# A change to a kernel

A Trainium2 kernel in raw Bass. Each change is traced through the code before it is run; then its result is given, and at the end why.

## The inputs

From the reference program:

~~~python
D_MODEL = 1024
BATCH = 1
SEQ = 256
DEPTH = 1
MIX_WIDTH = D_MODEL
POOL_WIDTH = MIX_WIDTH // 2
POOL_WINDOWS = (2, 4, 8, 16)
N_POOL_GROUPS = len(POOL_WINDOWS)
POOL_GROUP_WIDTH = POOL_WIDTH // N_POOL_GROUPS
ATTN_WIDTH = MIX_WIDTH - POOL_WIDTH
HEAD_DIM = 64
N_HEADS = ATTN_WIDTH // HEAD_DIM
IN_WIDTH = POOL_WIDTH + 3 * ATTN_WIDTH + N_HEADS
D_FF = 4 * D_MODEL
BLOCK_Q = 128
LN_EPS = 1e-5
NEG_INF = -1e30
ALPHA = float((2.0 * DEPTH) ** 0.25)
BETA = float((8.0 * DEPTH) ** -0.25)
DEPTH_2 = 2
N_MIXERS = 4
EPS = 1e-6
D_FF_2 = 2816
REL_BUCKETS = 32
REL_MAX_DIST = 2048
REL_HEADS = 8
A_HEADS = 8
A_HEAD_DIM = D_MODEL // A_HEADS
IDX_HEADS = 8
IDX_DIM = 64
TOPK_MAX = 256
Q_BLOCK = 128
A_SPLITS = (D_MODEL, 2 * D_MODEL, 3 * D_MODEL,
            3 * D_MODEL + IDX_HEADS * IDX_DIM,
            3 * D_MODEL + IDX_HEADS * IDX_DIM + IDX_DIM)
A_IN = 3 * D_MODEL + IDX_HEADS * IDX_DIM + IDX_DIM + IDX_HEADS
B_CHUNK = 128
B_HALF = 3 * D_MODEL
B_GROUPS = 8
def setup_inputs(seed=0):
    out = dict(first_inputs(seed))
    for name, value in second_inputs(seed + 1).items():
        if name != "x":
            out[name + "_2"] = value
    return out
def setup_inputs(seed=0):
    import zlib
    import numpy as np
    out = dict(_drawn_inputs(seed))
    spreads = {}
    factors = {'b_b_in_2': 3.995, 'b_ln_g_2': 3.398, 'b_ln_b_2': 8.0, 'b_b_sp_2': 3.303}
    for name, (base, spread) in spreads.items():
        noise = np.random.default_rng([zlib.crc32(name.encode()), seed]).standard_normal(out[name].shape)
        drawn = base * np.exp(spread * noise) if base else spread * noise
        out[name] = __import__('jax').numpy.asarray(drawn.astype(out[name].dtype))
    for name, factor in factors.items():
        out[name] = (out[name] * factor).astype(out[name].dtype)
    return out
~~~

## The kernel

This version passes the check below. Parts that the changes do not touch are left out, as marked.

~~~python
from collections import namedtuple
from contextlib import ExitStack
import numpy as np
import concourse.bass as bass
from concourse import mybir
F32 = mybir.dt.float32
F32R = mybir.dt.float32r
ACT = mybir.ActivationFunctionType
ALU = mybir.AluOpType
AX_X = mybir.AxisListType.X
P = 128
SEQ = 256
TT = SEQ // P
D = 1024
KD = D // P
N = 512
SLAB = 2048
RAW = 3
RING = 6
VW = 1024
VRING = 2
WIDTH = 512
HEADS = 8
DH1, DH2 = 64, 128
# ... lines 25 to 36 left out
FIRST_GATE = 12
def column_slabs(w, cols):
    part = w[:, cols].reshape(2, 4, P, N)
# ... lines 40 to 46 left out
def fused_slabs(up, down, width, chunks, cols):
    rows = row_slabs(down).reshape(chunks, width // 256, P, SLAB)
# ... lines 49 to 57 left out
    def upto(self, end):
        while self.next < min(end, self.total):
            self.one(self.next)
            self.next += 1
def spread(ap, dims):
    return bass.AP(tensor=ap.tensor, offset=ap.offset, ap=[ap.ap[0]] + dims)
Fused = namedtuple("Fused", "chunks tiles rows s lead start up down gated")
Unit = namedtuple("Unit", "kind m i last to factor wait")
def fused_shape(first, end, chunks, tiles):
    rows = tiles // 2
# ... lines 68 to 74 left out
def build(nc, dr):
    with ExitStack() as ctx:
        def sb(name, shape, dt=F32):
            return ctx.enter_context(nc.sbuf_tensor(name, shape, dt))
        def also(name, shape, words):
            return nc.alloc_sbuf_tensor_at(name, shape, F32, offset=nc.sbuf_base - 4 * words)
        def sem(name):
            return ctx.enter_context(nc.semaphore(name))
        def stage(name, signals, first=0, count=0):
            return namedtuple(name, "first end " + signals)(
                first, first + count, *[sem(f"{name}_{s}") for s in signals.split()])
# ... lines 86 to 88 left out
        vec = sb("vec", [P, VRING, VW])
        h = sb("h", [P, TT, D])
        xt = sb("xt", [P, 2, KD, SEQ], F32R)
# ... lines 92 to 94 left out
        htf = also("htf", [P, 2048], 2048)
        rb = sb("rb", [P, SEQ])
        bspb = sb("bspb", [P, 8, P])
        reg = sb("reg", [P, 7168])
        idr = sb("idr", [P, P], F32R)
        idf = sb("idf", [P, P])
        causal = sb("causal", [P, P])
        st = sb("st", [P, 264])
        acc = ctx.enter_context(nc.psum_tensor("acc", [P, 4, N], F32))
        mm = ctx.enter_context(nc.psum_tensor("mm", [P, 2, N], F32))
        tp = ctx.enter_context(nc.psum_tensor("tp", [P, 2, N], F32))
        SQ, RSTD, VAR, MV, BN, WI, PSC, BF, LRSTD = 0, 2, 4, 6, 10, 82, 106, 110, 166
        GAIN, BU = 192, 240
        CQ, MX, NEG, RS, REC, HALF, TOP = 112, 128, 132, 168, 148, 152, 156
        U1, V1, QT1, KT1, CF, NCF, GZ, GE = 0, 1024, 2048, 3072, 4096, 4352, 4608, 4864
# ... lines 110 to 114 left out
        vec_loaded = [sem(f"vec_loaded{i}") for i in range(VRING)]
        hi_done, lo_done, slab_used = sem("hi_done"), sem("lo_done"), sem("slab_used")
        const_loaded, half_set, idr_ready = sem("const_loaded"), sem("half_set"), sem("idr_ready")
# ... lines 118 to 128 left out
        PROJ = "unit_ready evac"
        ATT = ("sc_ready bias_ready p_ready tp_ready pt_ready pv_ready att_ready "
# ... lines 131 to 141 left out
            return Norm(order, 4 * i, TT * max(i - 1, 0), max(i - 1, 0), gain, split_to, *norm_sems)
        at = [0]
        def slabs(n):
# ... lines 145 to 152 stand in the diff
        mlp = stage("mlp", "unit_ready crossed evac hid_ready hi_ready ht_ready acc_ready", **slabs(4 * (DFF1 // 512)))
        l1 = stage("l1", LAYER)
        ffa = stage("ffa", FUSED, **slabs(3 * (DFF2 // 256)))
        a_in = stage("a_in", PROJ, **slabs(15))
        idx = stage("idx", "rel_ready relu_ready rel_used wi_copied wi_turned")
        att2 = stage("att2", ATT)
# ... lines 159 to 169 left out
        n0, n1, n2, n3, n4, n5, n6, n7 = (norm_stage(i, order, end) for i, (order, end) in enumerate((
# ... lines 171 to 187 left out
        IN_UNITS = unit_list(w_in, [("tokens", V1, N, None), ("wide", 0, 0, None), ("turned", QT1, N, DH1 ** -0.5),
# ... lines 189 to 195 left out
        GATE_UNIT = 2
        QI_UNIT = 4
        INDEX_AFTER = {4: 0, 5: 1, 8: 2, 9: 3}
        SELECT_AFTER = {6: (0, 0), 7: (0, 1), 9: (1, 0), 10: (1, 1)}
# ... lines 200 to 209 stand in the diff
            return ap.rearrange("p (i n) -> p i n", i=4)
        def place_of(g):
            return N * g if GROUPS[g][0] == 0 else 0
        def key_blocks(g):
            return sum(t + 1 for t, _ in GROUPS[:g])
        def xn_tile(t):
            return hid[:, :] if t == 0 else reg[:, 0:D]
        def acc_done(eng, src, ready, last):
            if last:
                eng.wait_ge(slab_used, src.end)
            else:
                eng.wait_ge(src.acc_ready, ready)
        def unit_done(eng, stg, f, c, i):
            if i == 0:
                eng.wait_ge(stg.unit_ready, c + 1)
# ... lines 225 to 272 left out
        def _(pq):
            def load_vec(v, free, count):
                if free is not None:
                    pq.wait_ge(free, count)
                src = dr["vectors"][v]
                pq.dma_start(vec[:, v % VRING, :],
                             bass.AP(tensor=src.tensor, offset=src.offset, ap=[[0, P], [1, VW]]))\
                  .then_inc(vec_loaded[v % VRING], 16)
            steps = [0]
            def power(n, value, eps, t, ready, base=0, to=LRSTD):
                pq.wait_ge(ready, base + t + 1)
                steps[0] += 1
                nc.gpsimd.tensor_scalar(st[:, VAR + t:VAR + t + 1], st[:, value:value + 1], eps, None,
                                        ALU.add).then_inc(pool_step, 1)
# ... lines 287 to 293 left out
            pq.dma_start(idf[:, :], dr["identity"]).then_inc(const_loaded, 16)
            pq.dma_start(causal[:, :], dr["causal"]).then_inc(const_loaded, 16)
            for place, name in ((reg[0:BUCKETS, BUCK:BUCK + DISTS], "buckets"),
# ... lines 297 to 299 left out
                                (st[0:HEADS, BF:BF + 1], "b_f"),
                                (st[:, GAIN:GAIN + 48], "gains"),
                                (st[:, BU:BU + 24], "bias_u")):
                pq.dma_start(place, dr[name]).then_inc(small_loaded, 16)
            nc.gpsimd.memset(st[:, HALF:HALF + 1], -0.5).then_inc(half_set, 1)
# ... lines 305 to 317 stand in the diff
            load_vec(2, n0.sum_ready, n0.groups + 4)
            load_vec(3, n0.sum_ready, n0.groups + 4)
            pq.wait_ge(table_stored, 16)
            table, tables = dr["table"], dr["tables"]
            pq.dma_start(tables, bass.AP(tensor=table.tensor, offset=table.offset,
                                         ap=[[0, P], [1, HEADS * DISTS]])).then_inc(tables_stored, 16)
# ... lines 324 to 350 left out
            rows = dr["vectors"][FIRST_GATE]
# ... lines 352 to 375 left out
        def _(act):
# ... lines 377 to 386 left out
            def xt_hi(n, g):
                j, t = n.order[g]
                act.wait_ge(n.tp_ready, n.groups + g + 1)
                to, src = xt[:, 0, 4 * j:4 * j + 4, t * P:(t + 1) * P], by_head(acc[:, 2 * t + j, :])
                if n.gain is None:
                    ins = nc.scalar.activation(to, src, ACT.Copy)
                else:
                    for k in range(4):
                        at = n.gain + 4 * j + k
                        ins = nc.scalar.activation(to[:, k, :], src[:, k, :], ACT.Copy, scale=st[:, at:at + 1])
                ins.then_inc(n.hi_ready, 1)
            def square(n, t):
# ... lines 399 to 401 left out
                nc.scalar.activation(reg[:, JUNK:JUNK + D], h[:, t, :], ACT.Square,
                                     scale=D ** -0.5, accum_out=st[:, SQ + t:SQ + t + 1])\
# ... lines 404 to 420 left out
            def fused(stg, f, n, gate):
                def crossed(c, i):
# ... lines 423 to 425 left out
                    pair = pair_of(stg, i)
                    nc.scalar.activation(halves_of(unit_buf(c, i)), pair[:, :, SEQ:N], ACT.Copy)\
                      .then_inc(stg.crossed, 1)
                def hidden_hi(c, i):
                    act.wait_ge(stg.hid_ready, 2 * c + i + 1)
                    if f.gated:
                        to, src = ht[:, c % 2, 0, i, :], unit_buf(c, i)[:, 0:SEQ]
                    else:
                        to = ht[:, c % 2, 0, 2 * i:2 * i + 2, :].rearrange("p q n -> p (q n)")
                        src = unit_buf(c, i)
                    nc.scalar.activation(to, src, ACT.Copy).then_inc(stg.hi_ready, 1)
# ... lines 437 to 461 left out
            def silu_gate(stg):
                def gate(c, i):
                    act.wait_ge(stg.scaled, 2 * c + i + 1)
# ... lines 465 to 467 left out
            def gelu_gate(c, i):
                for b in range(2):
                    act.wait_ge(mixb.scaled, 4 * c + 2 * i + b + 1)
# ... lines 471 to 483 stand in the diff
                            hid[:, place_of(g) + i * keys:place_of(g) + (i + 1) * keys],
                            s[:, i, :], ACT.Exp, bias=st[:, n:n + 1],
                            accum_out=st[:, r:r + 1])
                    ins.then_inc(a.p_ready, 1)
                def turned(g):
                    if g >= 2:
                        act.wait_ge(a.pv_ready, g)
                    for kb in range(GROUPS[g][0] + 1):
                        n = key_blocks(g) + kb
                        act.wait_ge(a.tp_ready, n + 1)
                        nc.scalar.activation(ptf[:, place_of(g) + kb * N:place_of(g) + (kb + 1) * N],
                                             tp[:, n % 2, :], ACT.Copy).then_inc(a.pt_ready, 1)
# ... lines 496 to 515 stand in the diff
                splits.upto(end + RING - 1)
                to_xt(1)
                splits.upto(end + RING)
            for i, ks in enumerate(PIECES[0:3]):
                act.dma_start(x_piece(ks), x_piece(ks, dr["x_turned"])).then_inc(piece_loaded[i], 16)
            for i, ks in enumerate(PIECES):
                act.wait_ge(piece_loaded[i], 32)
                nc.scalar.activation(x_part(0, ks), x_piece(ks), ACT.Copy).then_inc(x_hi, 1)
# ... lines 524 to 531 left out
            act.wait_ge(const_loaded, 32)
            nc.scalar.activation(idr[:, :], idf[:, :], ACT.Copy).then_inc(idr_ready, 1)
            for n, u in enumerate(IN_UNITS):
                if n == GATE_UNIT + 2:
                    z, e = reg[0:HEADS, GZ:GZ + SEQ], reg[0:HEADS, GE:GE + SEQ]
                    act.wait_ge(gates.z_ready, 1)
                    nc.scalar.activation(e, z, ACT.Abs).then_inc(gates.abs_ready, 1)
                    act.wait_ge(gates.abs_ready, 1)
# ... lines 540 to 554 stand in the diff
            norm(n1)
            fused(ffa, f_ffa, n1, silu_gate(ffa))
            norm(n2)
            def relus(g):
# ... lines 559 to 561 left out
                keys = 4 * P * (GROUPS[g][0] + 1)
                nc.scalar.activation(by_head(hlf[:, g % 2, 0:keys]), scores_of(g), ACT.Relu, scale=DI ** -0.5)\
                  .then_inc(idx.relu_ready, 1)
            for n, u in enumerate(A_UNITS[:-2]):
                splits.upto(u.m + (RING if n < LAST_A - 3 else 2))
                if n == 1:
# ... lines 568 to 574 stand in the diff
            fused(ffc, f_ffc, n4, silu_gate(ffc))
            norm(n5)
            for n, u in enumerate(B_UNITS):
                splits.upto(u.m + RING)
# ... lines 579 to 581 left out
                act.wait_ge(b_in.evac, n + 1)
# ... lines 583 to 587 left out
            act.wait_ge(n7.sq_ready, n7.tiles + 1)
            for j, to, done in ((0, VAR + 1, first_sum), (1, SQ + 1, n7.sq_ready)):
                act.wait_ge(n7.sum_ready, n7.groups + j + 3)
                nc.scalar.activation(reg[:, JUNK + j * N:JUNK + (j + 1) * N], h[:, 1, j * N:(j + 1) * N], ACT.Square,
                                     scale=D ** -0.5, accum_out=st[:, to:to + 1]).then_inc(done, 1)
            act.wait_ge(product_ready, 1)
            act.wait_ge(n7.rstd_ready, n7.tiles + 2)
            x = xn_tile(1)[:, N:D]
            nc.scalar.activation(x, x, ACT.Copy, scale=st[:, RSTD + 1:RSTD + 2]).then_inc(xn_ready_act, 1)
        @block.vector
        def _(dve):
            steps = [0]
            def step(ins):
                steps[0] += 1
                ins.then_inc(vector_step, 1)
                dve.wait_ge(vector_step, steps[0])
            def lo(m):
                dve.wait_ge(hi_done, m + 1)
                nc.vector.tensor_tensor(wlo[:, m % RING, :], raw[:, m % RAW, :], whi[:, m % RING, :],
                                        ALU.subtract).then_inc(lo_done, 1)
# ... lines 608 to 653 left out
            def xt_lo(n, g):
# ... lines 655 to 657 left out
                to, hi = xt[:, 1, place[0], place[1]], xt[:, 0, place[0], place[1]]
# ... lines 659 to 661 left out
                else:
                    for k in range(4):
                        at = n.gain + 4 * j + k
# ... lines 665 to 689 left out
            def fused(stg, f, n, unit):
                def taken(c, i):
                    dve.wait_ge(stg.crossed, 2 * c + i + 1)
                    pair = pair_of(stg, i)
# ... lines 694 to 696 left out
                def scaled(c, i):
                    for b in range(1 if f.gated else 2):
                        x = unit_buf(c, i)[:, b * SEQ:(b + 1) * SEQ]
                        nc.vector.tensor_tensor(x, x, rb[:, :], ALU.mult).then_inc(stg.scaled, 1)
                def hidden_lo(c, i):
                    dve.wait_ge(stg.hi_ready, 2 * c + i + 1)
                    if f.gated:
                        x = unit_buf(c, i)[:, 0:SEQ]
                        hi, to = ht[:, c % 2, 0, i, :], ht[:, c % 2, 1, i, :]
                    else:
                        x = unit_buf(c, i)
                        hi, to = (ht[:, c % 2, part, 2 * i:2 * i + 2, :].rearrange("p q n -> p (q n)")
# ... lines 709 to 758 left out
            def squared_unit(c, i):
                x = unit_buf(c, i)
                nc.vector.scalar_tensor_tensor(x, x, 0.0, x, ALU.max, ALU.mult).then_inc(mlp.hid_ready, 1)
            def mixed_unit(c, i):
# ... lines 763 to 772 left out
                nc.vector.tensor_tensor(x, mixed_of(c, i), x, ALU.mult).then_inc(mixb.hid_ready, 1)
            def normalize_v(c, t):
                part = slice(c % 2 * N, c % 2 * N + N)
# ... lines 776 to 785 left out
                step(nc.vector.scalar_tensor_tensor(x, x, st[:, MV + 2 * t:MV + 2 * t + 1], gain,
                                                    ALU.subtract, ALU.mult))
                nc.vector.scalar_tensor_tensor(x, x, st[:, LRSTD + t:LRSTD + t + 1], shift, ALU.mult, ALU.add)\
                  .then_inc(vln.done, 1)
            def attention(a, width, tiles, base, end, post, between, filler):
# ... lines 791 to 797 stand in the diff
                    mx, neg = st[:, MX:MX + 4], st[:, NEG + 4 * (g % 2):NEG + 4 * (g % 2) + 4]
                    step(nc.vector.tensor_reduce(mx, s, AX_X, ALU.max))
                    if a is att1:
                        cq = st[:, CQ + 8 * t + 4 * hh:CQ + 8 * t + 4 * hh + 4]
                        step(nc.vector.tensor_tensor(mx, mx, cq, ALU.add))
                        nc.vector.tensor_tensor(neg, cq, mx, ALU.subtract).then_inc(a.bias_ready, 1)
                    else:
                        nc.vector.tensor_scalar(neg, mx, -1.0, None, ALU.mult).then_inc(a.bias_ready, 1)
                def scaled(g):
                    dve.wait_ge(a.pv_ready, g + 1)
                    r = RS + 4 * g
                    step(nc.vector.reciprocal(st[:, REC:REC + 4], st[:, r:r + 4]))
                    if g == 2:
                        dve.wait_ge(a.xtp_ready, tiles // 4)
                    hh = GROUPS[g][1]
                    nc.vector.tensor_tensor(by_head(att[:, hh * 4 * width:(hh + 1) * 4 * width]),
                                            by_head(mm[:, g % 2, 0:4 * width]),
                                            spread(st[:, REC:REC + 4], [[1, 4], [0, width]]), ALU.mult)\
                      .then_inc(a.att_ready, 1)
                    dve.wait_ge(a.att_ready, g + 1)
                def turned(t):
                    for j in range(tiles // 4):
# ... lines 820 to 839 stand in the diff
                    return
                maxima(0)
                maxima(1)
                splits.upto(end + 1)
                between()
# ... lines 845 to 855 left out
            def evacuate(stg, n, u):
                dve.wait_ge(*u.wait)
                if u.kind == "wide" and stg is w_in:
                    nc.vector.tensor_scalar(reg[0:HEADS, GZ:GZ + SEQ], mm[0:HEADS, n % 2, 0:SEQ],
                                            st[0:HEADS, BF:BF + 1], None, ALU.add).then_inc(gates.z_ready, 1)
                    return
                if u.kind == "wide":
                    dve.wait_ge(n2.rb_ready, n2.rows + 1)
# ... lines 864 to 868 left out
                    ins.then_inc(stg.evac, 1)
                    return
                queries = stg is a_in and n in (QI_UNIT - 1, QI_UNIT)
                to = hid[:, u.i * N:(u.i + 1) * N] if queries else reg[:, u.to:u.to + N]
                if stg is a_in and u.kind == "tokens":
                    if n < 2:
                        dve.wait_ge(n2.rstd_ready, n2.tiles + u.i + 1)
# ... lines 876 to 884 left out
                ins.then_inc(stg.evac, 1)
# ... lines 886 to 892 left out
            for i, ks in enumerate(PIECES):
                dve.wait_ge(x_hi, i + 1)
                nc.vector.tensor_tensor(x_part(1, ks), x_piece(ks), x_part(0, ks), ALU.subtract).then_inc(x_lo, 1)
# ... lines 896 to 902 left out
            for b in range(2):
# ... lines 904 to 907 left out
                nc.vector.tensor_tensor(slab_half(wlo, 2, b), slab_half(raw, 2, b), slab_half(whi, 2, b),
                                        ALU.subtract).then_inc(lo_done if b == 1 else piece_lo, 1)
            splits.next = 3
            step(nc.vector.memset(reg[0:HEADS, ONES:ONES + SEQ], 1.0))
            for n, u in enumerate(IN_UNITS[:-2]):
                splits.upto(u.m + (3 if n < 2 else 4))
# ... lines 914 to 922 stand in the diff
                    step(nc.vector.scalar_tensor_tensor(z, z, 0.0, e, ALU.min, ALU.subtract))
                    step(nc.vector.tensor_tensor_scan(cf, reg[0:HEADS, ONES:ONES + SEQ], z, 0.0,
                                                      ALU.mult, ALU.add))
                    nc.vector.tensor_scalar(reg[0:HEADS, NCF:NCF + SEQ], cf, -1.0, None, ALU.mult)\
                      .then_inc(gates.cf_ready, 1)
# ... lines 928 to 967 stand in the diff
            for j in range(2):
                layer_sum(mlp, 0, j)
            layer_stats(l1, 0)
# ... lines 971 to 974 left out
            def index(g):
                t, hh = GROUPS[g]
                keys = P * (t + 1)
                score = reg[:, SCORE:SCORE + keys]
# ... lines 979 to 991 left out
            def select(t, part):
                keys = P * (t + 1)
                score, sel = reg[:, SCORE:SCORE + keys], reg[:, SEL + t * SEQ:SEL + t * SEQ + keys]
# ... lines 995 to 1017 left out
            def bias_and_select(g, s):
                t, hh = GROUPS[g]
                keys = P * (t + 1)
# ... lines 1021 to 1032 left out
            def stats(n):
                u = B_UNITS[n]
                dve.wait_ge(b_in.gelu_ready, n + 1)
                at = BN + 36 * u.i + 6 * (n // 2)
# ... lines 1037 to 1074 left out
        def _(pe):
# ... lines 1076 to 1089 left out
            def token_part(bank, m, t, ks, ready=None, release=False):
                for k in ks:
                    if k % 4 == 0:
                        pe.wait_ge(lo_done, m + k // 4 + 1)
                    ins = product(mm[:, bank, :], x_tile(k, t), col(m + k // 4, k % 4), k == 0, k == KD - 1)
                    if release and k % 4 == 3:
                        ins.then_inc(slab_used, 1)
                if ready is not None:
                    ins.then_inc(ready, 1)
            def token_unit(bank, m, t, last, ready):
                token_part(bank, m, t, range(KD), None if last else ready, last)
            def project(stg, n, u, middle=None):
                if n >= 2:
                    if stg is not w_in or n - 2 < GATE_UNIT:
                        pe.wait_ge(stg.evac, n - 1)
                    elif n - 2 == GATE_UNIT:
                        pe.wait_ge(gates.z_ready, 1)
                    else:
                        pe.wait_ge(stg.evac, n - 2)
                if u.kind == "tokens":
                    token_unit(n % 2, u.m, u.i, u.last, stg.unit_ready)
                elif u.kind == "turned":
                    for j in range(2):
                        if j == 1 and middle is not None:
                            middle()
                        for k in range(KD):
                            if k % 4 == 0:
                                pe.wait_ge(lo_done, u.m + k // 4 + 1)
                            ins = product(mm[:, n % 2, j * SEQ:(j + 1) * SEQ],
                                          col(u.m + k // 4, k % 4, (2 * u.i + j) * P, P), x_all(k),
                                          k == 0, k == KD - 1)
                            if u.last and j == 1 and k % 4 == 3:
                                ins.then_inc(slab_used, 1)
                    if not u.last:
                        ins.then_inc(stg.unit_ready, 1)
                else:
                    for k in range(KD):
                        if stg is w_in and k == 0:
                            pe.wait_ge(piece_lo, parts + 1)
                        elif k == (4 if stg is w_in else 0):
                            pe.wait_ge(lo_done, u.m + 1)
                        ins = product(mm[:, n % 2, 0:SEQ], wide(u.m, k, 0, P), x_all(k), k == 0, k == KD - 1)
                    ins.then_inc(slab_used, 1)
# ... lines 1133 to 1140 left out
            def out_slab(stg, t, j):
                n = stg.end - stg.first
                m = stg.first + j
                if t == 0:
                    pe.wait_ge(lo_done, m + 1)
                for k in range(2):
                    for half in range(2):
                        ins = product(acc[:, 2 * t + half, :], x_tile(2 * j + k, t), row(m, k, half),
                                      j == 0 and k == 0, j == n - 1 and k == 1)
                        if t == 0 and j == n - 1 and k == 1:
                            ins.then_inc(stg.acc_ready, 1)
                if t == 1:
                    ins.then_inc(slab_used, 1)
# ... lines 1154 to 1179 left out
            def fused(stg, f, norm, following=None):
# ... lines 1181 to 1322 left out
                if stg is mixb:
                    up(0, 0)
                    pe.wait_ge(b_in.evac, len(B_UNITS))
# ... lines 1326 to 1349 left out
                    tail_by_tile()
            def attention(a, score, value, width, out, between, filler, following, v_ready):
                tiles = HEADS * width // P
# ... lines 1353 to 1361 stand in the diff
                    pe.wait_ge(a.p_ready, g + 1)
                    for kb in range(t + 1):
# ... lines 1364 to 1370 stand in the diff
                            ins = nc.tensor.transpose(tp[:, n % 2, i * P:(i + 1) * P], hid[:, p:p + P],
                                                      idf[:, :])
                        ins.then_inc(a.tp_ready, 1)
                def values(g):
                    t, hh = GROUPS[g]
                    pe.wait_ge(a.pt_ready, key_blocks(g) + t + 1)
                    v_ready(g)
                    if g >= 2:
                        pe.wait_ge(a.att_ready, g - 1)
                    for i in range(4):
                        for kb in range(t + 1):
                            p = place_of(g) + kb * N + i * P
                            ins = nc.tensor.matmul(mm[:, g % 2, i * width:(i + 1) * width], ptf[:, p:p + P],
                                                   value(kb, 4 * hh + i), start=kb == 0, stop=kb == t)
# ... lines 1385 to 1390 stand in the diff
                            pe.wait_ge(a.xt_ready, g - 1)
                        for k in range(4):
                            ins = nc.tensor.transpose(tp[:, g % 2, k * P:(k + 1) * P],
                                                      att[:, (4 * j + k) * P:(4 * j + k + 1) * P], idf[:, :])
# ... lines 1395 to 1418 stand in the diff
                    pe.wait_ge(a.xt_ready, 2)
                    out_part(out, 1, 2, 0)
                    out_part(out, 1, 3, 0).then_inc(out.acc_ready, 1)
# ... lines 1422 to 1426 left out
                pe.wait_ge(a_in.evac, LAST_A - 1)
# ... lines 1428 to 1437 left out
                pe.wait_ge(a.xt_ready, tiles // 4)
# ... lines 1439 to 1446 left out
                pe.wait_ge(a.xt_ready, tiles // 4 + 1)
# ... lines 1448 to 1452 left out
                pe.wait_ge(a.xt_ready, tiles // 2)
# ... lines 1454 to 1461 left out
            for i, ks in enumerate(PIECES):
# ... lines 1463 to 1468 left out
                for t in range(TT):
                    for k in ks:
                        ins = product(mm[:, t, :], x_tile(k, t), col(k // 4, k % 4), k == 0, k == KD - 1)
                    if t == 0 and ks[-1] == KD - 1:
                        ins.then_inc(w_in.unit_ready, 1)
                if ks[-1] % 4 == 3:
                    ins.then_inc(slab_used, 1)
# ... lines 1476 to 1484 stand in the diff
            pe.wait_ge(gates.cf_ready, 1)
            pe.wait_ge(const_loaded, 32)
            for t in range(TT):
                ins = nc.tensor.transpose(tp[:, 0, 8 * t:8 * t + 8], reg[0:HEADS, CF + t * P:CF + (t + 1) * P],
# ... lines 1489 to 1508 stand in the diff
                def banded(out, t, kind, g, first, last):
                    b = (4 * kind + g) * P
                    return nc.tensor.matmul(out, reg[:, U1 + t * N + g * P:U1 + t * N + (g + 1) * P],
                                            band[:, b:b + P], start=first, stop=last)
                for p in range(2):
                    for q in range(2):
                        g, o = 2 * p + q, q * SEQ
                        banded(mm[:, p, o:o + P], 0, 0, g, True, True)
                        banded(mm[:, p, o + P:o + SEQ], 1, 1, g, True, False)
                        ins = banded(mm[:, p, o + P:o + SEQ], 0, 2, g, False, True)
                    ins.then_inc(pool.d_ready, 1)
                for p in range(2):
                    pe.wait_ge(pool.d_copied, p + 1)
                    for q in range(2):
                        g = 2 * p + q
                        ins = nc.tensor.matmul(mm[:, p, q * SEQ:(q + 1) * SEQ],
                                               reg[:, POOLW + g * P:POOLW + (g + 1) * P],
                                               htf[:, g * SEQ:(g + 1) * SEQ], start=True, stop=True)
# ... lines 1527 to 1533 stand in the diff
            def index_scores(g):
                t, hh = GROUPS[g]
                if g == 0:
                    pe.wait_ge(a_in.evac, QI_UNIT + 1)
                if g >= 2:
                    pe.wait_ge(idx.relu_ready, g - 1)
                keys = P * (t + 1)
                for i in range(4):
                    head = 4 * hh + i
# ... lines 1543 to 1561 left out
            pe.wait_ge(a_in.evac, LAST_A - 3)
# ... lines 1563 to 1569 left out
            def v_tile1(turn):
                pe.wait_ge(att2.att_ready, 1)
# ... lines 1572 to 1604 left out
def bands():
    s, to = np.arange(P)[:, None], np.arange(P)[None, :]
# ... lines 1607 to 1620 left out
def kernel(**inputs):
# ... lines 1622 to 1624 left out
    x, w_in, w_mix = a["x"][0], a["w_in"][0], a["a_w_in_2"][0]
# ... lines 1626 to 1655 left out
    rows = {"ln1_g": a["ln1_g"][0], "ln1_b": a["ln1_b"][0], "ln2_g": a["ln2_g"][0], "ln2_b": a["ln2_b"][0],
            "final": a["final_g_2"]}
    for j in range(3):
        part = slice(j * D, (j + 1) * D)
        rows[f"bias_v{j}"] = a["b_b_in_2"][0][HALF_B:][part]
        rows[f"gate_g{j}"], rows[f"gate_b{j}"] = a["b_ln_g_2"][0][part], a["b_ln_b_2"][0][part]
    s, to = np.arange(P)[None, :], np.arange(P)[:, None]
# ... lines 1663 to 1682 left out
    dr = {k: nc.dram_tensor(f"{k}_dram", v.shape, F32, kind="ExternalInput").ap() for k, v in arrays.items()}
    dr["table"] = nc.dram_tensor("table_dram", [HEADS, DISTS], F32, kind="Internal").ap()
    dr["tables"] = nc.dram_tensor("tables_dram", [P, HEADS * DISTS], F32, kind="Internal").ap()
    dr["out"] = nc.dram_tensor("out_dram", [SEQ, D], F32, kind="ExternalOutput").ap()
# ... lines 1687 to 1689 left out
~~~

## The check

Each version is built for the chip and then run in the instruction-level simulator with its race detector on. The run must end, and the outputs must be finite and agree with the reference within bounds. A version can fail by a data race, a semaphore race, a deadlock, NaN or inf, wrong values, a read of memory that it has not written, or a refusal by the build. The simulator fills memory that was never written with NaN and refuses most reads of bytes that still belong to an earlier tile. The race detector takes semaphore waits and drains, with what follows from them, as order. Queue order serves between TensorE's matmuls and transposes, except in the row-tile case below; on another engine it does not order a compute instruction's write after an earlier compute instruction's read, whatever the distance. It also counts as data races, when nothing orders them, two engines on one PSUM bank and 32-partition quadrant, reads included; two matmuls from different row tiles of one tiling mode into one bank and quadrant; and two Pool instructions in which different Q7 cores both read or both write the same 16 partitions, the cores being counted from each operand's start partition. A wait on an engine's compute instruction covers its earlier compute instructions. Most reads of SBUF or PSUM bytes last written under another tensor's name are refused, padding included.

## Change 1, to the kernel above

~~~diff
--- before.py
+++ after.py
@@ -145,8 +145,8 @@
             at[0] += n
             return dict(first=at[0] - n, count=n)
         w_in = stage("w_in", PROJ, **slabs(9))
-        gates = stage("gates", "z_ready abs_ready exp_ready ln_ready cf_ready nc_hi nc_ready cq_ready")
-        pool = stage("pool", "d_ready d_copied y_ready y_scaled hi_ready xt_ready")
+        gates = stage("gates", "z_ready abs_ready exp_ready ln_ready cf_ready nc_hi nc_ready cq_ready rows_ready rows_copied")
+        pool = stage("pool", "d_ready d_copied y_ready hi_ready xt_ready")
         att1 = stage("att1", ATT)
         w_out = stage("w_out", "acc_ready", **slabs(4))
         l0 = stage("l0", LAYER)
@@ -200,10 +200,11 @@
         GROUPS = [(t, hh) for t in range(TT) for hh in range(2)]
         ptf, att = hlf[:, 0, :], hlf[:, 1, :]
         nc_hi, nc_lo = ht[0:HEADS, 0, 1, 2, :], ht[0:HEADS, 0, 1, 3, :]
-        def scores_of(g, a=None):
-            at = 2 * (min(g, 1) if a is att1 else g % 2)
-            pair = acc[:, at:at + 2, :].rearrange("p b (i n) -> p (b i) n", i=2)
+        def scores_of(g):
+            pair = acc[:, 2 * (g % 2):2 * (g % 2) + 2, :].rearrange("p b (i n) -> p (b i) n", i=2)
             return pair[:, :, 0:P * (GROUPS[g][0] + 1)]
+        forget = acc[:, :, :].rearrange("p b (i n) -> p (b i) n", i=2)
+        forget_tile1 = vec[:, :, :].rearrange("p r (i n) -> p (r i) n", n=SEQ)
         def half_of(head):
             return 64 * (head % 4 // 2), (2 * (head // 4) + head % 2) * SEQ
         def by_head(ap):
@@ -305,13 +306,13 @@
             pq.wait_ge(gates.z_ready, 1)
             pq.dma_start(h[:, :, :].rearrange("p t d -> p (t d)")[:, 0:12 * P], dr["bands"])\
               .then_inc(bands_loaded, 16)
-            for v in range(VRING):
-                load_vec(v, None, 0)
             pq.wait_ge(table_copied, 1)
             pq.dma_start(dr["table"], reg[0:HEADS, TABLE:TABLE + DISTS]).then_inc(table_stored, 16)
             pq.wait_ge(pool.d_ready, 2)
             for t in range(TT):
                 pq.dma_start(h[:, t, :], dr["x"][t * P:(t + 1) * P, :]).then_inc(h_loaded, 16)
+            for v in range(VRING):
+                load_vec(v, att1.bias_ready, 4)
             pq.wait_ge(half_set, 1)
             for t in range(TT):
                 power(l0, MV + 2 * t + 1, LN_EPS, t, l0.var_ready)
@@ -471,13 +472,13 @@
                     x, at = unit_buf(c, i)[:, b * SEQ:(b + 1) * SEQ], BU + 4 * c + 2 * i + b
                     ins = nc.scalar.activation(x, x, ACT.Gelu_apprx_tanh, bias=st[:, at:at + 1])
                 ins.then_inc(mixb.gate_ready, 1)
-            def attention(a, tiles, base, end, between):
+            def attention(a, tiles, base, end, between=None):
                 def exps(g):
                     act.wait_ge(a.bias_ready, g + 1)
                     if g >= 2:
                         act.wait_ge(a.tp_ready, key_blocks(g))
                     keys = P * (GROUPS[g][0] + 1)
-                    s = scores_of(g, a)
+                    s = scores_of(g)
                     for i in range(4):
                         n, r = NEG + 4 * (g % 2) + i, RS + 4 * g + i
                         ins = nc.scalar.activation(
@@ -496,20 +497,29 @@
                 def to_xt(t):
                     for j in range(tiles // 4):
                         tp_to_xt(a.xtp_ready, tiles // 4 * t + j, base + 4 * j, t, a.hi_ready)
-                if a is att2:
-                    splits.upto(end + 1)
+                if a is att1:
+                    exps(0)
+                    exps(1)
+                    turned(0)
+                    turned(1)
+                    splits.upto(end + RING - 1)
+                    exps(2)
+                    between()
+                    exps(3)
+                    turned(2)
+                    splits.upto(end + RING)
+                    to_xt(0)
+                    turned(3)
+                    to_xt(1)
+                    return
+                splits.upto(end + 1)
                 exps(0)
                 exps(1)
-                splits.upto(end + 1)
-                between()
                 turned(0)
                 turned(1)
                 splits.upto(end + 4)
-                if a is att2:
-                    to_xt(0)
+                to_xt(0)
                 exps(2)
-                if a is att1:
-                    to_xt(0)
                 turned(2)
                 exps(3)
                 turned(3)
@@ -540,15 +550,19 @@
                     nc.scalar.activation(e, e, ACT.Exp, scale=-1.0).then_inc(gates.exp_ready, 1)
                     act.wait_ge(gates.exp_ready, 1)
                     nc.scalar.activation(e, e, ACT.Ln, bias=1.0).then_inc(gates.ln_ready, 1)
-                if n == GATE_UNIT + 4:
+                if n == GATE_UNIT + 3:
                     act.wait_ge(gates.cf_ready, 1)
                     nc.scalar.activation(nc_hi, reg[0:HEADS, NCF:NCF + SEQ], ACT.Copy).then_inc(gates.nc_hi, 1)
+                if n == GATE_UNIT + 4:
+                    act.wait_ge(gates.rows_ready, 1)
+                    nc.scalar.activation(forget_tile1[:, :, 0:P], forget[:, :, 0:P], ACT.Copy)\
+                      .then_inc(gates.rows_copied, 1)
                 splits.upto(u.m + RING)
             def pooled():
-                splits.upto(w_in.end + RING)
-                act.wait_ge(pool.y_scaled, 4)
-                nc.scalar.activation(xt[:, 0, 0:4, :].rearrange("p k n -> p (k n)"), htf[:, 1024:2048],
-                                     ACT.Copy).then_inc(pool.hi_ready, 1)
+                for g in range(4):
+                    act.wait_ge(pool.y_ready, g // 2 + 1)
+                    nc.scalar.activation(xt[:, 0, g, :], mm[:, g // 2, g % 2 * SEQ:(g % 2 + 1) * SEQ], ACT.Copy,
+                                         scale=st[:, PSC + g:PSC + g + 1]).then_inc(pool.hi_ready, 1)
             attention(att1, WIDTH // P, WIDTH // P, w_in.end, pooled)
             norm(n0, squares=False)
             fused(mlp, f_mlp, None, lambda c, i: None)
@@ -568,7 +582,7 @@
                     rb_copy(n2)
                 if n in INDEX_AFTER:
                     relus(INDEX_AFTER[n])
-            attention(att2, D // P, 0, a_in.end, lambda: None)
+            attention(att2, D // P, 0, a_in.end)
             norm(n3)
             fused(ffb, f_ffb, n3, silu_gate(ffb))
             norm(n4)
@@ -791,7 +805,7 @@
                 def maxima(g):
                     t, hh = GROUPS[g]
                     dve.wait_ge(a.sc_ready, g + 1)
-                    s = scores_of(g, a)
+                    s = scores_of(g)
                     post(g, s)
                     if g >= 2:
                         dve.wait_ge(a.p_ready, g - 1)
@@ -820,20 +834,19 @@
                         tp_to_xt(a.hi_ready, tiles // 4 * t + j, base + 4 * j, t, a.xt_ready)
                 if a is att1:
                     maxima(0)
+                    maxima(1)
+                    evacuate(w_in, len(IN_UNITS) - 2, IN_UNITS[-2])
                     splits.upto(end + 2)
-                    evacuate(w_in, len(IN_UNITS) - 2, IN_UNITS[-2])
-                    maxima(1)
+                    maxima(2)
+                    between()
+                    maxima(3)
                     splits.upto(end + 3)
-                    between()
-                    splits.upto(end + 4)
-                    maxima(2)
                     scaled(0)
                     scaled(1)
-                    splits.upto(end + 5)
+                    splits.upto(end + 4)
                     turned(0)
-                    maxima(3)
+                    scaled(2)
                     splits.upto(end + RING)
-                    scaled(2)
                     scaled(3)
                     filler()
                     turned(1)
@@ -914,9 +927,9 @@
                 if n == GATE_UNIT:
                     dve.wait_ge(small_loaded, 7 * 16)
                 evacuate(w_in, n, u)
-                if n > 0:
+                if n > 0 and n != GATE_UNIT + 2:
                     splits.upto(u.m + RING - 1)
-                if n == GATE_UNIT + 3:
+                if n == GATE_UNIT + 2:
                     z, e = reg[0:HEADS, GZ:GZ + SEQ], reg[0:HEADS, GE:GE + SEQ]
                     cf = reg[0:HEADS, CF:CF + SEQ]
                     dve.wait_ge(gates.ln_ready, 1)
@@ -928,40 +941,40 @@
                     dve.wait_ge(gates.nc_hi, 1)
                     nc.vector.tensor_tensor(nc_lo, reg[0:HEADS, NCF:NCF + SEQ], nc_hi, ALU.subtract)\
                       .then_inc(gates.nc_ready, 1)
+                    splits.upto(u.m + RING - 1)
+                if n == GATE_UNIT + 3:
+                    dve.wait_ge(const_loaded, 32)
+                    dve.wait_ge(gates.rows_ready, 1)
+                    for to, at in ((bspb[:, :, :], 0), (forget_tile1[:, :, P:SEQ], P)):
+                        nc.vector.tensor_tensor(to, forget[:, :, at:at + P], spread(causal[:, :], [[0, HEADS], [1, P]]),
+                                                ALU.add).then_inc(gates.rows_copied, 1)
                 if n == len(IN_UNITS) - 3:
                     dve.wait_ge(table_ready, 1)
                     nc.vector.tensor_copy(reg[0:HEADS, TABLE:TABLE + DISTS], tp[0:HEADS, 1, 0:DISTS])\
                       .then_inc(table_copied, 1)
                     dve.wait_ge(gates.cq_ready, 1)
                     step(nc.vector.tensor_copy(st[:, CQ:CQ + 16], tp[:, 0, 0:16]))
-            dve.wait_ge(const_loaded, 32)
-            def mask_diagonal(g, s):
-                keys = P * (GROUPS[g][0] + 1)
-                d = s[:, :, keys - P:keys]
-                step(nc.vector.tensor_tensor(d, d, spread(causal[:, :], [[0, 4], [1, P]]), ALU.add))
+            dve.wait_ge(gates.rows_copied, 3)
+            def forget_and_mask(g, s):
+                t, hh = GROUPS[g]
+                rows = (bspb, forget_tile1)[t]
+                step(nc.vector.tensor_tensor(s, s, rows[:, 4 * hh:4 * hh + 4, :], ALU.add))
             def pooled():
                 evacuate(w_in, len(IN_UNITS) - 1, IN_UNITS[-1])
                 for p in range(2):
                     dve.wait_ge(pool.d_ready, p + 1)
                     nc.vector.tensor_copy(htf[:, p * N:(p + 1) * N], mm[:, p, :]).then_inc(pool.d_copied, 1)
-                for p in range(2):
-                    dve.wait_ge(pool.y_ready, p + 1)
-                    for q in range(2):
-                        g = 2 * p + q
-                        nc.vector.tensor_scalar(htf[:, D + g * SEQ:D + (g + 1) * SEQ],
-                                                mm[:, p, q * SEQ:(q + 1) * SEQ],
-                                                st[:, PSC + g:PSC + g + 1], None, ALU.mult)\
-                          .then_inc(pool.y_scaled, 1)
-                dve.wait_ge(pool.hi_ready, 1)
-                nc.vector.tensor_tensor(xt[:, 1, 0:4, :].rearrange("p k n -> p (k n)"), htf[:, D:2 * D],
-                                        xt[:, 0, 0:4, :].rearrange("p k n -> p (k n)"), ALU.subtract)\
-                  .then_inc(pool.xt_ready, 1)
+                for g in range(4):
+                    dve.wait_ge(pool.hi_ready, g + 1)
+                    nc.vector.scalar_tensor_tensor(xt[:, 1, g, :], mm[:, g // 2, g % 2 * SEQ:(g % 2 + 1) * SEQ],
+                                                   st[:, PSC + g:PSC + g + 1], xt[:, 0, g, :],
+                                                   ALU.mult, ALU.subtract).then_inc(pool.xt_ready, 1)
             def first_sums():
                 dve.wait_ge(h_loaded, 16 * TT)
                 for j in range(2):
                     layer_sum(w_out, 0, j)
                 layer_stats(l0, 0)
-            attention(att1, DH1, WIDTH // P, WIDTH // P, w_in.end, mask_diagonal, pooled, first_sums)
+            attention(att1, DH1, WIDTH // P, WIDTH // P, w_in.end, forget_and_mask, pooled, first_sums)
             layer_rest(l0, n0, 0, 0)
             layer_tile1(l0, n0, w_out, 0)
             fused(mlp, f_mlp, None, squared_unit)
@@ -1353,9 +1366,9 @@
                 def scores(g):
                     t, hh = GROUPS[g]
                     if g >= 2:
-                        pe.wait_ge(a.p_ready, g if a is att1 else g - 1)
+                        pe.wait_ge(a.p_ready, g - 1)
                     for i in range(4):
-                        ins = score(scores_of(g, a)[:, i, :], t, 4 * hh + i, P * (t + 1))
+                        ins = score(scores_of(g)[:, i, :], t, 4 * hh + i, P * (t + 1))
                     ins.then_inc(a.sc_ready, 1)
                 def turn_probs(g):
                     t, hh = GROUPS[g]
@@ -1364,7 +1377,7 @@
                         n = key_blocks(g) + kb
                         if n >= 2:
                             pe.wait_ge(a.pt_ready, n - 1)
-                        if g == 2 and kb < tiles // 4:
+                        if g == (3 if a is att1 else 2) and kb < tiles // 4:
                             pe.wait_ge(a.xt_ready, kb + 1)
                         for i in range(4):
                             p = place_of(g) + (i * (t + 1) + kb) * P
@@ -1385,6 +1398,8 @@
                     ins.then_inc(a.pv_ready, 1)
                 def turn_att(t):
                     pe.wait_ge(a.att_ready, 2 * t + 2)
+                    if a is att1 and t == 0:
+                        pe.wait_ge(a.pt_ready, 3)
                     for j in range(tiles // 4):
                         g = tiles // 4 * t + j
                         if g >= 2:
@@ -1395,24 +1410,27 @@
                         ins.then_inc(a.xtp_ready, 1)
                 scores(0)
                 if a is att1:
-                    filler()
                     scores(1)
-                    between(lambda: (turn_probs(0), turn_probs(1)))
+                    pool_unit(0, 1)
+                    pool_unit(1, 0)
+                    turn_probs(0)
+                    turn_probs(1)
                     scores(2)
-                    pe.wait_ge(pool.xt_ready, 1)
+                    pool_unit(1, 1)
+                    scores(3)
+                    between()
+                    turn_probs(2)
+                    pe.wait_ge(pool.xt_ready, 4)
                     out_slab(out, 0, 0)
                     values(0)
                     values(1)
                     out_slab(out, 0, 1)
                     turn_att(0)
-                    scores(3)
-                    turn_probs(2)
-                    pe.wait_ge(a.xt_ready, 1)
-                    out_slab(out, 0, 2)
                     values(2)
                     turn_probs(3)
+                    out_slab(out, 0, 2)
+                    values(3)
                     out_slab(out, 0, 3)
-                    values(3)
                     out_slab(out, 1, 0)
                     turn_att(1)
                     out_slab(out, 1, 1)
@@ -1476,9 +1494,21 @@
             for n, u in enumerate(IN_UNITS[:-2]):
                 if n >= 2:
                     project(w_in, n, u)
-            pe.wait_ge(w_in.evac, len(IN_UNITS) - 4)
-            pool_bank, pool_unit = (len(IN_UNITS) - 2) % 2, IN_UNITS[-2]
-            token_part(pool_bank, pool_unit.m, 0, range(4))
+                if n == GATE_UNIT + 3:
+                    pe.wait_ge(gates.nc_ready, 1)
+                    pe.wait_ge(idr_ready, 1)
+                    for head in range(HEADS):
+                        pick = spread(idr[0:HEADS, head:head + 1], [[0, P]])
+                        nc.tensor.matmul(forget[:, head, :], pick, nc_hi, start=True, stop=False)
+                        ins = nc.tensor.matmul(forget[:, head, :], pick, nc_lo, start=False, stop=True)
+                    ins.then_inc(gates.rows_ready, 1)
+            def pool_unit(t, part):
+                n = len(IN_UNITS) - 2 + t
+                if part == 0:
+                    pe.wait_ge(w_in.evac, n - 2)
+                token_part(n % 2, IN_UNITS[n].m, t, range(4 * part, 4 * part + 4),
+                           w_in.unit_ready if (t, part) == (0, 1) else None, t == 1)
+            pool_unit(0, 0)
             pe.wait_ge(small_loaded, 7 * 16)
             nc.tensor.matmul(tp[0:HEADS, 1, 0:DISTS], reg[0:BUCKETS, REL:REL + HEADS],
                              reg[0:BUCKETS, BUCK:BUCK + DISTS], start=True, stop=True).then_inc(table_ready, 1)
@@ -1489,20 +1519,12 @@
                                           idf[0:HEADS, 0:HEADS])
             ins.then_inc(gates.cq_ready, 1)
             pe.wait_ge(w_in.evac, len(IN_UNITS) - 3)
-            pe.wait_ge(gates.nc_ready, 1)
-            pe.wait_ge(idr_ready, 1)
+            pe.wait_ge(gates.rows_copied, 3)
             def score1(out, t, head, keys):
                 r, c = half_of(head)
-                nc.tensor.matmul(out, reg[r:r + 64, QT1 + c + t * P:QT1 + c + (t + 1) * P],
-                                 reg[r:r + 64, KT1 + c:KT1 + c + keys], start=True, stop=False)
-                pick = spread(idr[0:HEADS, head:head + 1], [[0, P]])
-                nc.tensor.matmul(out, pick, nc_hi[:, 0:keys], start=False, stop=False)
-                return nc.tensor.matmul(out, pick, nc_lo[:, 0:keys], start=False, stop=True)
-            def pool_rest():
-                token_part(pool_bank, pool_unit.m, 0, range(4, KD), w_in.unit_ready)
-            def pooled(turn):
-                project(w_in, len(IN_UNITS) - 1, IN_UNITS[-1])
-                turn()
+                return nc.tensor.matmul(out, reg[r:r + 64, QT1 + c + t * P:QT1 + c + (t + 1) * P],
+                                        reg[r:r + 64, KT1 + c:KT1 + c + keys], start=True, stop=True)
+            def pooled():
                 pe.wait_ge(bands_loaded, 16)
                 pe.wait_ge(w_in.evac, len(IN_UNITS) - 1)
                 band = h[:, :, :].rearrange("p t d -> p (t d)")
@@ -1527,7 +1549,7 @@
                     ins.then_inc(pool.y_ready, 1)
             attention(att1, score1, lambda kb, head: reg[:, V1 + kb * N + head * DH1:
                                                          V1 + kb * N + (head + 1) * DH1],
-                      DH1, w_out, pooled, pool_rest, n0, lambda g: None)
+                      DH1, w_out, pooled, None, n0, lambda g: None)
             pe.wait_ge(idr_ready, 1)
             fused(mlp, f_mlp, n0, n1)
             fused(ffa, f_ffa, n1, n2)
~~~

### Trace

1. Hunks in order.
 - Stages: `gates` gains `rows_ready`, `rows_copied`; `pool` loses `y_scaled`.
 - `scores_of` now always uses acc banks 2*(g%2) and +1. `forget` views all of acc, `forget_tile1` all of vec.
 - Pool queue: the first two `load_vec` calls move behind `att1.bias_ready` 4.
 - ACT: attention is reordered for att1. `nc_hi` moves to n=5, a copy from `forget` to `forget_tile1` comes at n=6, and `pooled` reads mm directly into xt.
 - DVE: attention is reordered and the gate scan moves to n=4. At n=5 two adds go from `forget` to bspb and `forget_tile1`. `forget_and_mask` replaces `mask_diagonal`, and `pooled` reads mm against xt.
 - PE: the score waits change, the forget matmuls come after n=5, `pool_unit` is split, and `score1` loses its pick matmuls.

2. Shapes. acc is [128, 4, 512], and splitting 512 with i=2 gives `forget` [128, 8, 256]: heads 0,1 in bank 0 through heads 6,7 in bank 3. vec is [128, 2, 1024], and n=256 gives `forget_tile1` [128, 8, 256], exactly 2048 words. bspb is [128, 8, 128], matching `forget[:, :, 0:128]`. The causal spread is [8 with step 0, 128 with step 1]. All agree.

3. Accumulation. Do two heads in one bank spoil each other through `start=True`? Head 0 runs hi (start) then lo (add) before head 1's start clears the bank's written bits. The Trainium skill's PSUM page says that start clears bits and leaves data, and head 0 needs no further add. Both sums survive.

4. Row tiles. A head's score operands start at row 0 or 64: i=0,1 use r=0 in the first bank of the pair, i=2,3 use r=64 in the second. For g=0..3 the even bank always holds r=0 and the odd bank r=64, so one bank never receives two row tiles of that mode.

5. Unit numbering. The 9 slabs give V units n=0,1 (m=0), the gate unit n=2 (m=2), Q n=3,4 (m=3), K n=5,6 (m=5) and pool n=7,8 (m=7). GATE_UNIT+2, +3, +4 are therefore 4, 5, 6, and `IN_UNITS[:-2]` runs through n=6.

6. Could the gate chain deadlock?
 - ACT at n=3 runs `splits.upto(9)`. At n=4 it waits `z_ready`, given by DVE at n=2, and reaches `ln_ready`.
 - DVE at n=4 evacuates, waits `ln_ready` and gives `cf_ready`. ACT at n=5 waits that and gives `nc_hi` before its own `upto(11)`. DVE then gives `nc_ready`.
 - PE after n=5 waits `nc_ready`, runs 16 matmuls and gives `rows_ready`.
 - DVE at n=5 first does `upto(10)`, needing hi_done 10. ACT's `upto(11)` supplies it, given that slab 3 has been released by n=4's unit.
 The chain advances.

7. Readers of `forget`. ACT at n=6: `act.wait_ge(gates.rows_ready, 1)`, then an activation from `forget[:, :, 0:P]`, which touches banks 0 to 3 on all partitions. DVE at n=5: `dve.wait_ge(const_loaded, 32)`, `dve.wait_ge(gates.rows_ready, 1)`, then two `tensor_tensor` instructions reading `forget[:, :, 0:P]` and `forget[:, :, P:2P]`, again banks 0 to 3. Does anything order the ACT read against the DVE reads?
 - The waits name only PE's semaphore and a DMA's.
 - `rows_copied` is incremented by all three, but its waits (`rows_copied, 3`) stand later, on DVE after the loop and on PE before the scores. Neither engine waits on it between the reads.
 - Indirect order from ACT's side: before n=6, ACT's last work is `upto(11)`, whose slab 10 needs at most lo_done 8 through the raw ring and earlier slab use. DVE gave those before its n=5 adds.
 - From DVE's side: `upto(10)` needs hi_done 10, which ACT gives before its n=6 copy.
 - DVE's n=6 evacuation comes after the adds and feeds nothing that the ACT copy waits on.
 The reads are unordered, in both directions. The PSUM page says that ACT and DVE reading one bank and quadrant collide even when both only read, and the check counts exactly this as a data race. Distinct columns would not help.

8. Output regions of those three: ACT writes `forget_tile1[:, :, 0:P]`, DVE writes bspb and `forget_tile1[:, :, P:]`. These are disjoint in SBUF, so the fault lies on the PSUM side alone.

9. `pooled`. ACT for g=0 waits `y_ready` 1, reads mm bank 0 columns 0:256, and gives `hi_ready` 1. For g=1 it again waits `y_ready` 1 and reads bank 0 columns 256:512. DVE on `hi_ready` 1 reads bank 0 columns 0:256. ACT g=1 and DVE g=0 share bank 0 and all quadrants with no wait between them. Likewise ACT g=3 and DVE g=2 on bank 1. This is a second fault of the same kind. The older code had ACT read the htf copy after `y_scaled` 4, and that wait went with its removal.

10. vec reload. Pool waits `bias_ready` 4, raised after maxima(3), whose `post` reads `forget_tile1` and is followed by a `step` wait. The late DMA therefore cannot overwrite rows still being read. `power` follows on that queue and needs `l0.var_ready`, which comes from DVE after attention; no cycle shows.

11. bspb is also filled for the B mixer, by lines left out. `small_loaded` 7*16 matches seven other names, so that load is not among them; nothing further is assumed about its order.

12. Score reuse: scores(2) waits `p_ready` 1, so exps(0) has finished with banks 0,1. scores(3) waits `p_ready` 2, covering banks 2,3. ACT's exps(2) precedes its `between`, and DVE's maxima(2) likewise, so these orders agree with PE's.

13. Weighing: step 7 is met first, in the projection phase, and is unordered on every schedule; step 9 repeats the pattern in attention. Neither hangs or changes simulated values as read. The forecast is a data race, by ACT and DVE reading the same acc banks after `rows_ready`.

Verdict before the run: it fails with a data race (chance of passing: 5 in 100).

### Result

The version failed with a data race.

~~~text
PsumBankConflict: PSUM bank conflict (core 0): Activation READ(acc) and the earlier DVE READ(acc) both use PSUM bank 0, partitions 0-31, and nothing orders them: the earlier instruction is DVE instruction #32 and engine Activation is only synchronized with DVE instructions through #27.
Prior Instruction I-2552 : DVE TensorTensor out=[dt.float32@vec_set+128:[[2048, 128], [256, 8], [1, 128]]] in=[dt.float32@acc_set+128:[[2048, 128], [256, 8], [1, 128]], dt.float32@causal_set:[[128, 128], [0, 8], [1, 128]]] op=AluOpType.add  update:S[gates_rows_copied]++1
Current Instruction I-724 : ACT Activation wait:S[gates_rows_ready]>=1 out=[dt.float32@vec_set:[[2048, 128], [256, 8], [1, 128]]] in=[dt.float32@acc_set:[[2048, 128], [256, 8], [1, 128]], 0, 1, 0] func=ActivationFunctionType.Copy  update:S[gates_rows_copied]++1
~~~

## Trying a fix

Step 7 found it: Activation I-724, waiting only on `gates_rows_ready`, reads acc while DVE's #32, I-2552, may still read bank 0; Activation knows DVE only through #27. Step 9 names the same slip in `pooled`. Both pairs need a cross-engine wait; existing counts suffice.

~~~diff
--- before.py
+++ after.py
@@ -555,5 +555,5 @@
                     nc.scalar.activation(nc_hi, reg[0:HEADS, NCF:NCF + SEQ], ACT.Copy).then_inc(gates.nc_hi, 1)
                 if n == GATE_UNIT + 4:
-                    act.wait_ge(gates.rows_ready, 1)
+                    act.wait_ge(gates.rows_copied, 2)
                     nc.scalar.activation(forget_tile1[:, :, 0:P], forget[:, :, 0:P], ACT.Copy)\
                       .then_inc(gates.rows_copied, 1)
@@ -966,5 +966,5 @@
                     nc.vector.tensor_copy(htf[:, p * N:(p + 1) * N], mm[:, p, :]).then_inc(pool.d_copied, 1)
                 for g in range(4):
-                    dve.wait_ge(pool.hi_ready, g + 1)
+                    dve.wait_ge(pool.hi_ready, 2 * (g // 2) + 2)
                     nc.vector.scalar_tensor_tensor(xt[:, 1, g, :], mm[:, g // 2, g % 2 * SEQ:(g % 2 + 1) * SEQ],
                                                    st[:, PSC + g:PSC + g + 1], xt[:, 0, g, :],
~~~

`rows_copied` 2 can come only from DVE's two adds, since ACT's own increment follows its wait; DVE's wait on `rows_ready` carries PE's order along. The adds need nothing later from ACT, so no cycle appears. In `pooled`, counts 2,2,4,4 keep DVE off each mm bank until both ACT reads end, and ACT never waits for DVE between them. The late bspb load and other unprinted lines may still hide a fault. Chance of passing: 83 in 100.

The patched version passed the check.

The pass confirms that the ACT and DVE reads of acc, and those of each mm bank in `pooled`, are now ordered in the simulator; neither hunk was tested alone, and the patched version was not run on a chip. The patch cures the fault. It gives up only the overlap of ACT and DVE reads on shared banks; every part of the change stays. The forecast's "late bspb load" rests on left-out lines, since no printed line places that load.

## Why change 1 failed

The deciding rule stands in the check and in the PSUM page of the Trainium skill: two engines on one bank and 32-partition quadrant conflict when nothing orders them, reads included, even at disjoint columns. Before the change the forget rows were added inside the score matmuls, so no engine copied them out of acc on their own, and ACT's `pooled` read htf in SBUF after `y_scaled` 4.

A chip could be harmed: the page measured ScalarE-read with VectorE-read collisions as raising `PSUM_COLLISION`, mostly with wrong data in the colliding readers. Whether these instructions overlap in time on a chip was not tested.

The trace in hindsight. Step 7 decided it, naming the reported pair and the reason. Step 9's second fault was not run to a message. The patched version does not have it.

Step 13's "Neither hangs or changes simulated values as read" was left open by the first run, which stopped at the conflict. The pass of the patched version, which only adds order, shows that the change's arithmetic agrees with the reference in the simulator. Step 10 places the source of `l0.var_ready` after attention, but `first_sums`, which ends in `layer_stats(l0, 0)`, is passed as `filler` and runs inside attention, before `turned(1)`; if the left-out `layer_stats` raises that semaphore, tile 0's count comes there. Its finding of no cycle is unaffected. Recounted: eight heads at 256 columns fill four banks, and n=5 and n=6 are `GATE_UNIT + 3` and `+ 4`.

Step 5's unit numbers and step 6's ring arithmetic rest partly on left-out lines (`unit_list`, the slab loader). Step 11's count of seven names also rests partly on left-out lines, since only four of the names are printed. Step 11 leaves the other bspb load open; the pass of the patched version settles it for the simulator.

To carry over. When a change lets two engines access one PSUM bank and 32-partition quadrant, reads included, check that a wait, or a chain of waits, orders the two accesses, since disjoint columns of a bank do not separate them. When a copy that stood between two readers is removed, list the waits that went with it.
